# A change to a kernel

A Trainium2 kernel in raw Bass. Each change is traced through the code before it is run; then its result is given, and at the end why.

## The inputs

From the reference program:

~~~python
D_MODEL = 1024
BATCH = 1
SEQ = 256
DEPTH = 2
HEAD_DIM = 64
N_HEADS_A = 8
N_HEADS_B = 8
WIDTH_AB = (N_HEADS_A + N_HEADS_B) * HEAD_DIM
IN_AB = 3 * WIDTH_AB + N_HEADS_B
DILATED_CONFIGS = ((128, 1), (512, 4), (2048, 16))
ROPE_THETA = 500000.0
ROPE_DIM = HEAD_DIM // 4
BLOCK = 128
HGRN_EXPAND = 128
N_HEADS_C = D_MODEL // HGRN_EXPAND
HGRN_DK = HGRN_EXPAND
HGRN_DV = D_MODEL // N_HEADS_C
HGRN_CHUNK = 64
D_FF = 2816
N_EXPERTS = 8
TOP_K = 2
D_FF_EXPERT = 3584
N_EVEN = (DEPTH + 1) // 2
N_ODD = DEPTH // 2
EPS = 1e-6
kernel_name = "hybrid_dilated_fox_hgrn2_moe"
_drawn_inputs = setup_inputs
def setup_inputs(seed: int = 0) -> dict:
    key = jax.random.key(seed)
    ks = jax.random.split(key, 20)
    def w(k, shape, fan_in):
        return jax.random.normal(k, shape, jnp.float32) * fan_in ** -0.5
    def gain(k, shape):
        return 1.0 + 0.02 * jax.random.normal(k, shape, jnp.float32)
    x = jax.random.normal(ks[0], (BATCH, SEQ, D_MODEL), jnp.float32)
    offsets = jax.random.randint(ks[1], (BATCH, 1), 0, 4096, dtype=jnp.int32)
    positions = offsets + jnp.arange(SEQ, dtype=jnp.int32)[None, :]
    return {
        "x": x,
        "positions": positions,
        "norm_mix": gain(ks[2], (DEPTH, D_MODEL)),
        "norm_ffn": gain(ks[3], (DEPTH, D_MODEL)),
        "w_in_ab": w(ks[4], (N_EVEN, D_MODEL, IN_AB), D_MODEL),
        "fgate_bias": 3.0 + 0.5 * jax.random.normal(ks[5], (N_EVEN, N_HEADS_B), jnp.float32),
        "w_out_ab": w(ks[6], (N_EVEN, WIDTH_AB, D_MODEL), WIDTH_AB),
        "w_in_c": w(ks[7], (N_ODD, D_MODEL, 4 * D_MODEL), D_MODEL),
        "lower_bounds": 0.1 * jax.random.normal(ks[8], (DEPTH, D_MODEL), jnp.float32),
        "gnorm_c": gain(ks[9], (N_ODD, HGRN_DV)),
        "w_out_c": w(ks[10], (N_ODD, D_MODEL, D_MODEL), D_MODEL),
        "w_gate_ffn": w(ks[11], (N_EVEN, D_MODEL, D_FF), D_MODEL),
        "w_up_ffn": w(ks[12], (N_EVEN, D_MODEL, D_FF), D_MODEL),
        "w_down_ffn": w(ks[13], (N_EVEN, D_FF, D_MODEL), D_FF),
        "router": w(ks[14], (N_ODD, D_MODEL, N_EXPERTS), D_MODEL),
        "w_gate_moe": w(ks[15], (N_ODD, N_EXPERTS, D_MODEL, D_FF_EXPERT), D_MODEL),
        "w_up_moe": w(ks[16], (N_ODD, N_EXPERTS, D_MODEL, D_FF_EXPERT), D_MODEL),
        "w_down_moe": w(ks[17], (N_ODD, N_EXPERTS, D_FF_EXPERT, D_MODEL), D_FF_EXPERT),
        "norm_final": gain(ks[18], (D_MODEL,)),
    }
def setup_inputs(seed=0):
    import zlib
    import numpy as np
    out = dict(_drawn_inputs(seed))
    spreads = {}
    factors = {}
    for name, (base, spread) in spreads.items():
        noise = np.random.default_rng([zlib.crc32(name.encode()), seed]).standard_normal(out[name].shape)
        drawn = base * np.exp(spread * noise) if base else spread * noise
        out[name] = __import__('jax').numpy.asarray(drawn.astype(out[name].dtype))
    for name, factor in factors.items():
        out[name] = (out[name] * factor).astype(out[name].dtype)
    return out
~~~

## The kernel

This version passes the check below. Parts that the changes do not touch are left out, as marked.

~~~python
from contextlib import ExitStack
import numpy as np
import concourse.bass as bass
from concourse import mybir
ALU = mybir.AluOpType
ACT = mybir.ActivationFunctionType
F32 = mybir.dt.float32
F32R = mybir.dt.float32r
I32 = mybir.dt.int32
U32 = mybir.dt.uint32
AX_X = mybir.AxisListType.X
P = 128
SEQ = 256
T = SEQ // P
D = 1024
KD = D // P
HD = 64
NHA = 8
NHB = 8
NH = NHA + NHB
# ... lines 21 to 30 left out
RAW = 6
SPLIT = 3
CHUNK_F = 2048
WORK = 4
# ... lines 35 to 38 left out
def shape_constants():
    c = np.zeros((P, C_END), np.float32)
    c[:, C_ID:C_ID + P] = np.eye(P)
    half = ROPE_DIM // 2
# ... lines 43 to 63 left out
    onehot = np.zeros((NHB, NHB, SEQ), np.float32)
# ... lines 65 to 69 left out
    for n, w in enumerate(LEVELS):
# ... lines 71 to 82 stand in the diff
          gnorm_c, w_out_c, w_gate_ffn, w_up_ffn, w_down_ffn, router, w_gate_moe, w_up_moe,
# ... lines 84 to 105 left out
        for half in range(2):
# ... lines 107 to 109 left out
    C_ORDER = (2, 3, 0, 1, 4, 5, 6, 7)
# ... lines 111 to 133 left out
    position = {key: n for n, (key, _) in enumerate(stream)}
    N0 = len(stream)
    PER_ITEM = 3 * GE
# ... lines 137 to 142 stand in the diff
        sems = {}
        def sem(name):
            if name not in sems:
                sems[name] = ctx.enter_context(nc.semaphore(name))
            return sems[name]
# ... lines 148 to 163 left out
        XN = sb("XN", [P, T, D])
        raw = sb("raw", [P, RAW, CHUNK_F])
        hi_lo = sb("hi_lo", [P, SPLIT, 2, CHUNK_F], F32R)
        xt = sb("xt", [P, 4096], F32R)
        hT = sb("hT", [P, 2, 2, 512], F32R)
        with ExitStack() as before:
            def sb1(name, shape, dt=F32):
                return before.enter_context(nc.sbuf_tensor(name, shape, dt))
# ... lines 172 to 177 stand in the diff
        ye = sb("ye", [P, D])
# ... lines 179 to 191 stand in the diff
        gain = {"mix0": 0, "mix1": KD, "ffn0": 2 * KD, "ffn1": 3 * KD}
        NORMS = ["mix0", "ffn0", "mix1", "ffn1", "final"]
# ... lines 194 to 207 stand in the diff
            return sem(f"bank_full{i}")
        def bank_free(i):
            return sem(f"bank_free{i}")
        def evacuated(eng, key):
            b, use = work.where[key]
            eng.wait_ge(bank_free(b), use)
        def product(eng, key):
# ... lines 215 to 220 stand in the diff
        def split_high(act, key):
            n = position[key]
            act.wait_ge(full(n % RAW), 32 * (n // RAW + 1))
            if before_in_slot[key] is not None:
                act.wait_ge(*done_at[before_in_slot[key]])
            nc.scalar.activation(parts_of(key)[0], raw[:, n % RAW, :], ACT.Copy).then_inc(sem("split_hi"), 1)
        def split_low(dve, key):
            n = position[key]
            dve.wait_ge(sem("split_hi"), n + 1)
            nc.vector.tensor_tensor(parts_of(key)[1], raw[:, n % RAW, :], parts_of(key)[0].bitcast(F32),
                                    ALU.subtract).then_inc(sem("split_lo"), 1)
# ... lines 232 to 236 left out
        item_keys += [("ht", GE - 1)] + [("y", n) for n in range(4)]
# ... lines 238 to 244 stand in the diff
            return sem(f"expert_full{n % BANKS_E}"), i * USES + (n // BANKS_E + 1)
# ... lines 246 to 271 left out
        def passes(eng, items):
            items(0)
            eng.wait_ge(sem("overflow_ready"), 1)
            more = eng.value_load(overflow[0:1, 0:1], min_val=0, max_val=1)
# ... lines 276 to 282 stand in the diff
        VC = A[3][:, :].rearrange("p (t n) -> p t n", t=T)
        SG = A[4][:, :].rearrange("p (t n) -> p t n", t=T)
# ... lines 285 to 291 left out
            return LV[:, n % 2], LV[:, n % 2]
# ... lines 293 to 300 stand in the diff
            def transposed(src, name, ready):
# ... lines 302 to 316 left out
            def half_used(last, key):
                halves_used[0] += 1
                last.then_inc(sem("half_used"), 1)
                done_at[key] = (sem("half_used"), halves_used[0])
            def three(out, stationary, moving, start, stop):
                (sh, sl), (mh, ml) = stationary, moving
# ... lines 323 to 329 stand in the diff
                    w = [v.rearrange("p (k n) -> p k n", k=4) for v in split(key)]
                    for j in range(4):
                        for k in range(4):
                            x_ = [v[:, 4 * half + k, :] for v in (HTH, HTL)]
                            last = three(banks[j][0][:, 0:SEQ], [v[:, k, P * j:P * j + P] for v in w], x_,
# ... lines 335 to 361 stand in the diff
                for c in range(2):
# ... lines 363 to 382 left out
            last.then_inc(bank_full(b), 1)
            project_T("ab", 0, "qa")
            project_T("ab", 1, "ka")
            project("ab", 2, "va")
            for n, name in enumerate(("qa", "ka")):
                for jj in range(2):
# ... lines 389 to 422 stand in the diff
                last.then_inc(bank_full(b), 1)
            def values(h):
                evacuated(pe, ("p", h))
                if h % NHA == 0:
# ... lines 427 to 447 stand in the diff
            for g in range(FG + 1):
                if g < FG:
                    banks = [claim(("gu", g, t)) for t in range(T)]
# ... lines 451 to 466 left out
                if g > 0:
# ... lines 468 to 477 left out
                    done_at[("ff", i, 2)] = (sem("down_used"), i + 1)
# ... lines 479 to 486 stand in the diff
                        for jj in range(4):
                            evacuated(pe, (f"q{half}", jj))
                        pe.wait_ge(sem("kc_ready"), 1)
                    else:
# ... lines 491 to 497 stand in the diff
                            else:
                                hh, t = 2 * g + i // 2, i % 2
                                lhs, rhs = kk[:, hh, P * t:P * t + P], qq[:, hh, P * t:P * t + P]
# ... lines 501 to 513 stand in the diff
                        if t == 0:
                            last = nc.tensor.matmul(o, AT[:, i, 0, :], VC[:, 0, P * h:P * h + P], start=True, stop=True)
                        else:
                            nc.tensor.matmul(o, AX_[:, i, :], VC[:, 0, P * h:P * h + P], start=True, stop=False)
# ... lines 518 to 523 stand in the diff
            pe.wait_ge(sem("wr_in"), 16)
            ps, b = claim("router")
# ... lines 526 to 614 left out
            def items(p):
                with pe.Fori(0, NE // 2 - 1) as m:
                    for u in range(2):
                        item(m * 2 + (NE * p + u), u, False)
                item(NE * p + NE - 2, 0, False)
                item(NE * p + NE - 1, 1, True)
            passes(pe, items)
        @block.sync
        def _(sp):
# ... lines 624 to 637 left out
            def items(p):
                for kind, g, n in PASS_START:
                    sp.wait_ge(sem("split_lo"), p * NE * PER_ITEM + N0 + n - RAW + 1)
                    load(N0 + n, expert_parts(kind, 0, g))
                def item(i, e, last):
                    for g in range(GE):
                        for kind, gg, n in item_splits(i, g, last):
                            sp.wait_ge(sem("split_lo"), n + (N0 - RAW + 1))
                            off = item_splits(0, g, last)
                            place = N0 + [q for k_, g_, q in off if (k_, g_) == (kind, gg)][0]
                            load(place, expert_parts(kind, e + gg // GE, gg % GE))
                with sp.Fori(0, NE // 2 - 1) as m:
                    for u in range(2):
                        item(m * 2 + (NE * p + u), m * 2 + u, False)
                item(NE * p + NE - 2, NE - 2, False)
                item(NE * p + NE - 1, NE - 1, True)
            passes(sp, items)
            for t in range(T):
                sp.wait_ge(sem("out_ready"), t + 1)
                sp.dma_start(out[0, P * t:P * t + P, :], XN[:, t, :]).then_inc(sem("out_done"), 16)
            sp.wait_ge(sem("out_done"), 16 * T)
        @block.gpsimd
# ... lines 660 to 665 stand in the diff
                    evacuated(pool, (f"g{c}", t))
                    sgv = SG[:, t, 512 * c:512 * c + 512].rearrange("p (h n) -> p h n", h=4)
                    nc.gpsimd.tensor_tensor(sgv, sgv, gnorm[:, :].unsqueeze(1).to_broadcast([P, 4, P]),
                                            ALU.mult).then_inc(sem("gate_ready"), 1)
        @block.scalar
        def _(act):
# ... lines 672 to 678 left out
            act.dma_start(onehot, c_onehot).then_inc(sem("onehot_in"), 16)
# ... lines 680 to 692 left out
            def evacuate_T(name, g):
                for j in range(KD // 2):
                    ps, b = product(act, (name, j))
                    if g is None:
                        nc.scalar.activation(HTH[:, 2 * j:2 * j + 2, :], ps[:, :].rearrange("p (u q) -> p u q", u=2),
                                             ACT.Copy).then_inc(sem("xt_high"), 1)
                    else:
                        for kk in range(2):
                            k = 2 * j + kk
                            last = nc.scalar.activation(HTH[:, k, :], ps[:, 256 * kk:256 * kk + 256], ACT.Copy,
                                                        scale=vec_cols[:, g + k:g + k + 1])
# ... lines 704 to 709 stand in the diff
            norm(0, (sem("x_in"), 16))
            evacuated(act, "vecs")
            evacuate_T("mix0", gain["mix0"])
            def copy_T(name, dst, scale, func=ACT.Copy):
                for j in range(4):
# ... lines 715 to 724 stand in the diff
            act.wait_ge(sem("fox_abs"), 1)
            nc.scalar.activation(fox[:, 3, :], fox[:, 3, :], ACT.Exp, scale=-1.0).then_inc(sem("fox_exp"), 1)
            act.wait_ge(sem("fox_exp"), 1)
# ... lines 728 to 744 stand in the diff
                    act.wait_ge(sem("max_ready"), h + 1)
                    for t in range(T):
                        s_ = S[h % SRING][:, P * t:P * t + P * (t + 1)]
# ... lines 748 to 761 stand in the diff
# ... lines 762 to 764 left out
            for g in range(FG + 1):
                if g > 0:
                    ps, b = product(act, ("ht", g - 1))
                    nc.scalar.activation(hT[:, (g - 1) % 2, 0, :], ps[:, :], ACT.Copy).then_inc(sem("hT_high"), 1)
# ... lines 769 to 795 left out
            high("c", C_ORDER[4], 0)
            act.wait_ge(sem("f_ready"), 1)
            nc.scalar.activation(BC[:, :, :], BC[:, :, :], ACT.Ln).then_inc(sem("logf_ready"), 1)
# ... lines 799 to 817 stand in the diff
                    if n >= 3:
                        act.wait_ge(*done_at[("level", half, n - 2)])
                    elif half == 1:
                        act.wait_ge(*done_at[("level", 0, NLV - (1 if (NLV - n) % 2 else 0))])
                    for r in range(2):
                        width = P if n == 1 else LEVELS[n - 2]
                        dst, src = (v.rearrange("p h (m side z) -> p (h m) side z", side=2, z=width)[:, :, r, :]
# ... lines 825 to 830 stand in the diff
# ... lines 831 to 904 left out
            def items(p):
                if p:
                    pass_start(p, PASS_START)
                with act.Fori(0, NE // 2 - 1) as m:
                    for u in range(2):
                        item(m * 2 + (NE * p + u), u, False)
                item(NE * p + NE - 2, 0, False)
                item(NE * p + NE - 1, 1, True)
# ... lines 913 to 916 left out
        def _(dve):
            count = [0]
            def link(ins):
                count[0] += 1
                ins.then_inc(sem("dve_chain"), 1)
                dve.wait_ge(sem("dve_chain"), count[0])
# ... lines 923 to 932 left out
            def evacuate_T(name, g):
                for j in range(KD // 2):
                    b, _ = work.where[(name, j)]
# ... lines 936 to 948 left out
            def low(*key):
                split_low(dve, key)
# ... lines 951 to 979 left out
            nc.vector.tensor_copy(vec_cols[:, :], ps[:, 0:6 * KD]).then_inc(bank_free(b), 1)
            evacuated(dve, "vecs")
            norm(0)
# ... lines 983 to 989 stand in the diff
            nc.vector.scalar_tensor_tensor(fox[:, 3, :], fox[:, 2, :], -1.0, fox[:, 2, :], ALU.mult, ALU.max)\
                .then_inc(sem("fox_abs"), 1)
            link(nc.vector.tensor_scalar(fox[:, 2, :], fox[:, 2, :], 0.0, None, ALU.min))
            link(nc.vector.memset(fox[:, 4, :], 1.0))
# ... lines 994 to 1008 stand in the diff
                    ps, b = product(dve, (name, t))
                    nc.vector.tensor_copy(dst[:, t, c0:c0 + 512], ps[:, :]).then_inc(bank_free(b), 1)
            low("ab", 1, 1)
# ... lines 1012 to 1014 left out
            copy_tokens("va", V, 0)
            rotate("qa", 0)
# ... lines 1017 to 1033 stand in the diff
                    if h >= SRING:
                        dve.wait_ge(bank_full(work.where[("p", h - SRING)][0]), work.where[("p", h - SRING)][1])
                    ps, b = product(dve, ("s", h))
                    m = score_mask["a" if h < NHA else "b"]
                    for t in range(T):
                        at = slice(P * t, P * t + P * (t + 1))
# ... lines 1040 to 1044 left out
                    nc.vector.tensor_scalar(small[:, MX + 2 * h:MX + 2 * h + 2], small[:, MX + 2 * h:MX + 2 * h + 2],
                                            -1.0, None, ALU.mult).then_inc(sem("max_ready"), 1)
                if 1 <= i <= NH:
# ... lines 1048 to 1050 left out
                    for t in range(T):
                        s_ = S[h % SRING][:, P * t:P * t + P * (t + 1)]
                        last = nc.vector.tensor_scalar(s_, s_, small[:, RI + 2 * h + t:RI + 2 * h + t + 1], None, ALU.mult)
# ... lines 1054 to 1062 stand in the diff
            nc.vector.tensor_copy(level_mask[:, :, :], level_words).then_inc(sem("level_masks"), 1)
# ... lines 1064 to 1067 left out
            for g in range(FG + 1):
                if g > 0:
                    b, _ = work.where[("ht", g - 1)]
# ... lines 1071 to 1077 left out
                if g < FG:
                    for t in range(T):
                        b, _ = work.where[("gu", g, t)]
# ... lines 1081 to 1112 left out
            nc.vector.tensor_scalar(KC[:, :, :], BC[:, :, :], -1.0, 1.0, ALU.mult, ALU.add).then_inc(sem("kc_ready"), 1)
            dve.wait_ge(sem("kc_ready"), 1)
            nc.vector.tensor_scalar(BC[:, :, :], BC[:, :, :], 2.0 ** -63, None, ALU.max).then_inc(sem("f_ready"), 1)
            low("c", C_ORDER[3], 1)
# ... lines 1117 to 1132 stand in the diff
                                                    ALU.mult, ALU.add)
# ... lines 1134 to 1157 left out
            def scale_operands(half, n):
                width = P if n == 1 else LEVELS[n - 2]
                for r, src in enumerate((KC, QC)):
                    dst, sv = (v.rearrange("p h (m side z) -> p (h m) side z", side=2, z=width)[:, :, r, :]
# ... lines 1162 to 1167 stand in the diff
                    nc.vector.tensor_copy(AX_, ps[:, :].rearrange("p (h q) -> p h q", h=4)).then_inc(bank_free(b), 1)
                    return
                for g in range(2):
# ... lines 1171 to 1179 left out
                    last.then_inc(bank_free(b), 1)
                evacuated(dve, ("lv", half, n, 1))
            dve.wait_ge(sem("level_masks"), 1)
            for half in range(2):
# ... lines 1184 to 1189 stand in the diff
                for n in range(1, NLV + 1):
                    dve.wait_ge(sem("decay_ready"), half * NLV + n)
                    if n < NLV:
# ... lines 1193 to 1198 stand in the diff
                    evacuated(dve, ("hgrn_o", half, t))
            heads = XN[:, :, :].rearrange("p t (h n) -> p (t h) n", n=P)
# ... lines 1201 to 1204 left out
            nc.vector.tensor_scalar(hm, hm, 1.0 / P, EPS, ALU.mult, ALU.add).then_inc(sem("head_ms"), 1)
# ... lines 1206 to 1313 left out
            def items(p):
                if p:
                    pass_start(p, PASS_START)
                with dve.Fori(0, NE // 2 - 1) as m:
                    for u in range(2):
                        item(m * 2 + (NE * p + u), u, False)
                item(NE * p + NE - 2, 0, False)
                item(NE * p + NE - 1, 1, True)
                for n in range(4):
                    dve.wait_ge(*e_read(("y", n), NE * p + NE - 1))
# ... lines 1324 to 1349 left out
~~~

## The check

Each version is built for the chip and then run in the instruction-level simulator with its race detector on. The run must end, and the outputs must be finite and agree with the reference within bounds. A version can fail by a data race, a semaphore race, a deadlock, NaN or inf, wrong values, a read of memory that it has not written, or a refusal by the build. The simulator fills memory that was never written with NaN and refuses most reads of bytes that still belong to an earlier tile. The race detector takes semaphore waits and drains, with what follows from them, as order. Queue order serves between TensorE's matmuls and transposes, except in the row-tile case below; on another engine it does not order a compute instruction's write after an earlier compute instruction's read, whatever the distance. It also counts as data races, when nothing orders them, two engines on one PSUM bank and 32-partition quadrant, reads included; two matmuls from different row tiles of one tiling mode into one bank and quadrant; and two Pool instructions in which different Q7 cores both read or both write the same 16 partitions, the cores being counted from each operand's start partition. A wait on an engine's compute instruction covers its earlier compute instructions. Most reads of SBUF or PSUM bytes last written under another tensor's name are refused, padding included.

## Change 1, to the kernel above

~~~diff
--- before.py
+++ after.py
@@ -71,12 +71,13 @@
         level[:, n, :] = (s // (2 * w) == t // (2 * w)) & (s % (2 * w) < w) & (t % (2 * w) >= w)
     return {"c_float": c, "c_onehot": onehot, "c_level": level}
 class Turns:
-    def __init__(self, n):
-        self.n, self.at, self.used, self.where = n, 0, [0] * n, {}
+    def __init__(self, n, first=0, where=None):
+        self.n, self.first, self.at, self.used = n, first, 0, {}
+        self.where = {} if where is None else where
     def take(self, key):
-        place = self.at % self.n
+        place = self.first + self.at % self.n
         self.at += 1
-        self.used[place] += 1
+        self.used[place] = self.used.get(place, 0) + 1
         self.where[key] = (place, self.used[place])
         return self.where[key]
 def trunk(nc, x, positions, norm_mix, norm_ffn, w_in_ab, fgate_bias, w_out_ab, w_in_c, lower_bounds,
@@ -137,6 +138,7 @@
     assert PER_ITEM % RAW == 0
     ITEM_POS = 5
     work = Turns(WORK)
+    side = Turns(4, WORK, work.where)
     with ExitStack() as ctx:
         def sb(name, shape, dt=F32):
             return ctx.enter_context(nc.sbuf_tensor(name, shape, dt))
@@ -172,6 +174,7 @@
             A = [sb1(f"A{i}", [P, 2048]) for i in range(5)]
             arena = sb1("arena", [P, 3072])
             hbuf = sb1("hbuf", [P, 2, T * 256])
+            gate_rows = sb1("gate_rows", [P, SEQ], F32R)
         hi_lo_e = sb("hi_lo_e", [P, SPLIT, 2, CHUNK_F], F32R)
         sel = sb("sel", [P, T, P])
         selT = sb("selT", [P, 2, T * P])
@@ -179,13 +182,15 @@
         hexp = sb("hexp", [P, 2, 256])
         HTH, HTL = (xt[:, 2048 * m:2048 * m + 2048].rearrange("p (k q) -> p k q", k=KD) for m in range(2))
         XE = xt[:, :].rearrange("p (par m k q) -> p par m k q", par=2, m=2, k=KD)
-        onehot = A[3][0:NHB, 0:2048].rearrange("p (h q) -> p h q", h=NHB)
+        onehot = A[1][0:NHB, 0:2048].rearrange("p (h q) -> p h q", h=NHB)
+        gate_cols = hT[:, :, :, :].rearrange("p a b q -> p (a b q)").rearrange("p (h q) -> p h q", h=NHB)
         rope = arena[:, 0:6 * SEQ].rearrange("p (a q) -> p a q", a=6)
         fox = arena[0:NHB, 6 * SEQ:12 * SEQ].rearrange("p (a q) -> p a q", a=6)
         level_words = A[4][:, 0:len(LEVELS) * P].bitcast(I32).rearrange("p (n q) -> p n q", q=P)
         pos_i = A[4][:, 0:SEQ].bitcast(I32)
         psum = [ctx.enter_context(nc.psum_tensor(f"work{i}", [P, 512], F32)) for i in range(WORK)]
         acc = [ctx.enter_context(nc.psum_tensor(f"acc{i}", [P, 512], F32)) for i in range(4)]
+        psum += acc
         ident = consts[:, C_ID:C_ID + P]
         perm = consts[:, C_PERM:C_PERM + P]
         score_mask = {"a": consts[:, C_MA:C_MA + 3 * P], "b": consts[:, C_MB:C_MB + 3 * P]}
@@ -194,14 +199,17 @@
         SS, MS, RS = 0, 2, 4
         MX, SM, RI = 8, 40, 72
         LBC, OML = 104, 112
-        QK = {"qa": A[0][:, 0:1024], "ka": A[0][:, 1024:2048], "qb": A[1][:, 0:1024], "kb": A[1][:, 1024:2048]}
-        QK = {n: v.rearrange("p (j q) -> p j q", j=4) for n, v in QK.items()}
+        Q = {"a": A[0][:, :].rearrange("p (j s q) -> p j s q", s=2, q=SEQ),
+             "b": A[1][:, :].rearrange("p (j s q) -> p j s q", s=2, q=SEQ)}
+        K = {"a": A[3][:, 0:1024].rearrange("p (j q) -> p j q", q=SEQ),
+             "b": A[3][:, 1024:2048].rearrange("p (j q) -> p j q", q=SEQ)}
+        RAW_ROT = {"qa": hbuf[:, :, :].rearrange("p a (j q) -> p (a j) q", q=SEQ), "ka": K["a"]}
         V = A[2][:, :].rearrange("p (t n) -> p t n", t=T)
         SRING = 4
         S = [A[4][:, 384 * i:384 * i + 384] for i in range(SRING)]
         PT = [XN[:, 0, 0:384], XN[:, 0, 384:768], XN[:, 1, 0:384]]
         cosT, sinT = rope[:, 0, :], rope[:, 1, :]
-        rtmp = hbuf[:, 0, :]
+        rtmp = A[4][:, 1536:2048]
         def full(i):
             return sem(f"raw_full{i}")
         def bank_full(i):
@@ -215,6 +223,9 @@
             b, use = work.where[key]
             eng.wait_ge(bank_full(b), use)
             return psum[b], b
+        def product_of(key):
+            b, use = work.where[key]
+            return bank_full(b), use
         NLV = len(LEVELS) + 1
         def parts_of(key):
             return hi_lo[:, split_slot[key], 0, :], hi_lo[:, split_slot[key], 1, :]
@@ -238,7 +249,7 @@
         assert len(item_keys) % BANKS_E == 0
         USES = len(item_keys) // BANKS_E
         item_at = {key: n for n, key in enumerate(item_keys)}
-        ebank = psum + [acc[2], acc[3]]
+        ebank = psum[0:WORK] + [acc[2], acc[3]]
         ybank = [acc[0], acc[1]]
         def e_full(key, i):
             n = item_at[key]
@@ -276,7 +287,7 @@
             with eng.If(more > 0):
                 items(1)
         def filled(b):
-            return bank_full(b), work.used[b]
+            return bank_full(b), (work if b < WORK else side).used[b]
         done_at = {}
         moe = {}
         BC, KC, QC = (A[i][:, :].rearrange("p (h q) -> p h q", h=NHC) for i in range(3))
@@ -293,8 +304,8 @@
         block = ctx.enter_context(nc.Block())
         @block.tensor
         def _(pe):
-            def claim(key):
-                b, use = work.take(key)
+            def claim(key, turns=work):
+                b, use = turns.take(key)
                 if use > 1:
                     pe.wait_ge(bank_free(b), use - 1)
                 return psum[b], b
@@ -323,7 +334,7 @@
                 nc.tensor.matmul(out, sh, mh, start=start, stop=False, skip_group_check=True)
                 nc.tensor.matmul(out, sh, ml, start=False, stop=False, skip_group_check=True)
                 return nc.tensor.matmul(out, sl, mh, start=False, stop=stop, skip_group_check=True)
-            def project_T(name, c, out_name):
+            def project_T_steps(name, c, out_name):
                 banks = [claim((out_name, j)) for j in range(4)]
                 for half in range(2):
                     key = (name, c, half)
@@ -335,27 +346,36 @@
                                          half == k == 0, half == 1 and k == 3)
                         if half:
                             last.then_inc(bank_full(banks[j][1]), 1)
-                    if not half:
-                        half_used(last, key)
-                done_at[key] = filled(banks[3][1])
+                            if j == 3:
+                                done_at[key] = filled(banks[3][1])
+                        elif j == 3:
+                            half_used(last, key)
+                        yield
             def token_product(key, half, outs, start_k, stop):
                 w = [v.rearrange("p (k n) -> p k n", k=4) for v in split(key)]
-                lasts = []
                 for t in range(T):
                     for k in range(4):
                         x_ = [v[:, 4 * half + k, P * t:P * t + P] for v in (HTH, HTL)]
                         last = three(outs[t], x_, [v[:, k, :] for v in w], half == k == 0, half == 1 and k == 3)
                     yield last
-            def project(name, c, out_name):
+            def project_steps(name, c, out_name):
                 banks = [claim((out_name, t)) for t in range(T)]
                 for half in range(2):
                     key = (name, c, half)
                     for t, last in enumerate(token_product(key, half, [b[0][:, :] for b in banks], 0, 0)):
                         if half:
                             last.then_inc(bank_full(banks[t][1]), 1)
-                    if not half:
-                        half_used(last, key)
-                done_at[key] = filled(banks[1][1])
+                            if t == T - 1:
+                                done_at[key] = filled(banks[t][1])
+                        elif t == T - 1:
+                            half_used(last, key)
+                        yield
+            def project_T(name, c, out_name):
+                for _ in project_T_steps(name, c, out_name):
+                    pass
+            def project(name, c, out_name):
+                for _ in project_steps(name, c, out_name):
+                    pass
             def out_project(name, frees, sums):
                 if frees:
                     pe.wait_ge(sem("acc_free"), frees)
@@ -389,34 +409,31 @@
                     evacuated(pe, (name, 2 * jj))
                     evacuated(pe, (name, 2 * jj + 1))
                     ps, b = claim(("rot", name, jj))
-                    nc.tensor.matmul(ps[:, :], perm, QK[name][:, 2 * jj:2 * jj + 2, :],
+                    nc.tensor.matmul(ps[:, :], perm, RAW_ROT[name][:, 2 * jj:2 * jj + 2, :],
                                      start=True, stop=True).then_inc(bank_full(b), 1)
-            project_T("ab", 3, "qb")
-            project_T("ab", 4, "kb")
-            project("ab", 5, "vb")
             def scores(h):
-                kind, j, r = ("a" if h < NHA else "b"), (h % NHA) // 2, HD * (h % 2)
-                q, k = QK["q" + kind][r:r + HD, j, :], QK["k" + kind][r:r + HD, j, :]
+                kind = "a" if h < NHA else "b"
+                q, k = Q[kind][:, (h % NHA) // 2, h % 2, :], K[kind][:, (h % NHA) // 2, :]
                 if h == 0:
                     pe.wait_ge(sem("rope_ready"), 4)
+                    pe.wait_ge(sem("queries_cleared"), 2)
                 if h == NHA:
                     for n in ("qb", "kb"):
                         for jj in range(4):
                             evacuated(pe, (n, jj))
                     pe.wait_ge(sem("fox_ready"), 1)
-                ps, b = claim(("s", h))
+                ps, b = claim(("s", h), side)
                 for t in range(T):
                     o = ps[:, P * t:P * t + P * (t + 1)]
                     last = nc.tensor.matmul(o, q[:, P * t:P * t + P], k[:, 0:P * (t + 1)],
                                             start=True, stop=(kind == "a"))
                     if kind == "b":
-                        e = onehot[:, h - NHA, :]
-                        nc.tensor.matmul(o, fox[:, 0, P * t:P * t + P], e[:, 0:P * (t + 1)], start=False, stop=False)
-                        last = nc.tensor.matmul(o, e[:, 0:P], fox[:, 1, 0:P * (t + 1)], start=False, stop=True)
+                        last = nc.tensor.matmul(o, gate_rows[:, P * t:P * t + P], gate_cols[:, h - NHA, 0:P * (t + 1)],
+                                                start=False, stop=True)
                 last.then_inc(bank_full(b), 1)
             def probs_T(h):
                 pe.wait_ge(sem("probs_ready"), h + 1)
-                ps, b = claim(("p", h))
+                ps, b = claim(("p", h), side)
                 s = S[h % SRING]
                 for n, blk in enumerate((s[:, 0:P], s[:, P:2 * P], s[:, 2 * P:3 * P])):
                     last = nc.tensor.transpose(ps[:, P * n:P * n + P], blk, ident)
@@ -427,21 +444,33 @@
                     for t in range(T):
                         evacuated(pe, ("va" if h < NHA else "vb", t))
                 pair = h // 2
-                if h % 2 == 0 and pair >= 4:
-                    pe.wait_ge(sem("ot_ready"), pair - 3)
-                o = acc[pair % 4][HD * (h % 2):HD * (h % 2) + HD, 0:SEQ]
+                if h % 2 == 0:
+                    claim(("o", pair), side)
+                b = work.where[("o", pair)][0]
+                o = psum[b][HD * (h % 2):HD * (h % 2) + HD, 0:SEQ]
                 pt = PT[h % 3]
                 nc.tensor.matmul(o, V[:, 0, HD * h:HD * h + HD], pt[:, 0:2 * P], start=True, stop=False)
-                nc.tensor.matmul(o[:, P:2 * P], V[:, 1, HD * h:HD * h + HD], pt[:, 2 * P:3 * P],
-                                 start=False, stop=True).then_inc(sem("values_done"), 1)
+                last = nc.tensor.matmul(o[:, P:2 * P], V[:, 1, HD * h:HD * h + HD], pt[:, 2 * P:3 * P],
+                                        start=False, stop=True)
+                last.then_inc(bank_full(b) if h % 2 else sem("even_values"), 1)
+            def later_projections():
+                yield from project_T_steps("ab", 3, "qb")
+                yield from project_T_steps("ab", 4, "kb")
+                yield from project_steps("ab", 5, "vb")
+            pieces = later_projections()
             for i in range(NH + 3):
                 if i < NH:
                     scores(i)
+                if i < 10:
+                    for _ in range(2):
+                        next(pieces, None)
                 if 2 <= i < NH + 2:
                     probs_T(i - 2)
                 if i >= 3:
                     values(i - 3)
-            pe.wait_ge(sem("ot_ready"), NH // 2)
+            assert next(pieces, "done") == "done"
+            for pair in range(NH // 2):
+                evacuated(pe, ("o", pair))
             out_project("oab", 0, 0)
             transposed(XN, "ffn0", (sem("xn_ready"), 4))
             pe.wait_ge(sem("acc_free"), 4)
@@ -479,8 +508,10 @@
             transposed(XN, "mix1", (sem("xn_ready"), 6))
             for c, name in ((2, "f0"), (3, "f1"), (0, "q0"), (1, "q1")):
                 project_T("c", c, name)
-            for c, name in ((4, "v0"), (5, "v1"), (6, "g0"), (7, "g1")):
-                project("c", c, name)
+            def c_pieces():
+                for c, name in ((4, "v0"), (5, "v1"), (6, "g0"), (7, "g1")):
+                    yield from project_steps("c", c, name)
+            pieces = c_pieces()
             for half in range(2):
                 for n in range(len(LEVELS) + 2):
                     if n == 0:
@@ -491,7 +522,7 @@
                         pe.wait_ge(sem("level_ready"), half * NLV + n)
                     kk, qq = level_operands(half, n)
                     for g in range(1 if n == 1 else 2):
-                        ps, b = claim(("lv", half, n, g))
+                        ps, b = claim(("lv", half, n, g), side)
                         for i in range(4):
                             if n == 1:
                                 lhs, rhs = kk[:, i, 0:P], qq[:, i, P:2 * P]
@@ -501,13 +532,14 @@
                             last = nc.tensor.matmul(ps[:, P * i:P * i + P], lhs, rhs, start=True, stop=True)
                         last.then_inc(bank_full(b), 1)
                     done_at[("level", half, n)] = filled(b)
+                    next(pieces, None)
                 evacuated(pe, ("lv", half, 1, 0))
                 for g in range(2):
                     evacuated(pe, ("lv", half, NLV, g))
                 for t in range(T):
                     evacuated(pe, (f"v{half}", t))
                 for t in range(T):
-                    ps, b = claim(("hgrn_o", half, t))
+                    ps, b = claim(("hgrn_o", half, t), side)
                     for i in range(4):
                         o = ps[:, P * i:P * i + P]
                         h = 4 * half + i
@@ -518,6 +550,7 @@
                             last = nc.tensor.matmul(o, AT[:, i, 1, :], VC[:, 1, P * h:P * h + P], start=False, stop=True)
                     last.then_inc(bank_full(b), 1)
                 done_at[("at", half)] = filled(b)
+            assert next(pieces, "done") == "done"
             transposed(XN, "hgrn_out", (sem("hgrn_ready"), 1))
             out_project("oc", 8, 4)
             transposed(XN, "ffn1", (sem("xg_ready"), 1))
@@ -660,6 +693,11 @@
         def _(pool):
             for b in range(BANKS_E):
                 pool.sem_inc(sem(f"expert_free{b}"), 1)
+            nc.gpsimd.memset(A[0][:, :], 0.0).then_inc(sem("queries_cleared"), 1)
+            nc.gpsimd.memset(gate_rows[:, :].bitcast(F32), 0.0).then_inc(sem("gates_cleared"), 1)
+            nc.gpsimd.memset(hT[:, :, :, :].bitcast(F32), 0.0).then_inc(sem("gates_cleared"), 1)
+            pool.wait_ge(sem("onehot_placed"), 2)
+            nc.gpsimd.memset(A[1][:, :], 0.0).then_inc(sem("queries_cleared"), 1)
             pool.wait_ge(sem("gnorm_in"), 16)
             for c in range(2):
                 for t in range(T):
@@ -704,6 +742,10 @@
                         last.then_inc(sem("xt_high"), 1)
             def high(*key):
                 split_high(act, key)
+            act.wait_ge(sem("onehot_in"), 16)
+            act.wait_ge(sem("gates_cleared"), 2)
+            for r in (0, 32):
+                nc.scalar.activation(gate_cols[r:r + NHB], onehot, ACT.Copy).then_inc(sem("onehot_placed"), 1)
             high("ab", 0, 0)
             high("ab", 0, 1)
             high("ab", 1, 0)
@@ -715,10 +757,10 @@
                     ps, b = product(act, (name, j))
                     nc.scalar.activation(dst[:, j, :], ps[:, 0:SEQ], func, scale=scale).then_inc(bank_free(b), 1)
             high("ab", 1, 1)
-            copy_T("qa", QK["qa"], HD ** -0.5)
+            copy_T("qa", RAW_ROT["qa"], HD ** -0.5)
             high("ab", 2, 0)
             high("ab", 2, 1)
-            copy_T("ka", QK["ka"], 1.0)
+            copy_T("ka", K["a"], 1.0)
             high("ab", 3, 0)
             act.wait_ge(sem("angle_ready"), 1)
             nc.scalar.activation(rope[:, 0:2, :], rope[:, 2:4, :], ACT.Sin).then_inc(sem("trig_ready"), 1)
@@ -728,17 +770,33 @@
             nc.scalar.activation(fox[:, 3, :], fox[:, 3, :], ACT.Ln, bias=1.0).then_inc(sem("fox_ln"), 1)
             high("ab", 3, 1)
             high("ab", 4, 0)
-            high("ab", 4, 1)
-            copy_T("qb", QK["qb"], HD ** -0.5)
-            high("ab", 5, 0)
-            high("ab", 5, 1)
-            copy_T("kb", QK["kb"], 1.0)
-            high("oab", 0, 0)
-            high("oab", 0, 1)
-            high("oab", 1, 0)
+            def queries_b(j):
+                ps, b = product(act, ("qb", j))
+                nc.scalar.activation(Q["b"][0:HD, j, 0, :], ps[0:HD, 0:SEQ], ACT.Copy, scale=HD ** -0.5)
+                nc.scalar.activation(Q["b"][HD:P, j, 1, :], ps[HD:P, 0:SEQ], ACT.Copy, scale=HD ** -0.5)\
+                    .then_inc(bank_free(b), 1)
+            def keys_b(j):
+                ps, b = product(act, ("kb", j))
+                nc.scalar.activation(K["b"][:, j, :], ps[:, 0:SEQ], ACT.Copy).then_inc(bank_free(b), 1)
+            def beside_head(i):
+                if i == 2:
+                    high("ab", 4, 1)
+                    act.wait_ge(sem("queries_cleared"), 2)
+                if i in (2, 3):
+                    queries_b(2 * i - 4)
+                    queries_b(2 * i - 3)
+                if i == 4:
+                    high("ab", 5, 0)
+                if i == 6:
+                    high("ab", 5, 1)
+                if i in (6, 7):
+                    keys_b(2 * i - 12)
+                    keys_b(2 * i - 11)
+                if i in (8, 9, 10):
+                    high("oab", *((0, 0), (0, 1), (1, 0))[i - 8])
             def head_pair_out(pair):
-                act.wait_ge(sem("values_done"), 2 * pair + 2)
-                nc.scalar.activation(HTH[:, pair, :], acc[pair % 4][:, 0:SEQ], ACT.Copy).then_inc(sem("out_high"), 1)
+                ps, b = product(act, ("o", pair))
+                nc.scalar.activation(HTH[:, pair, :], ps[:, 0:SEQ], ACT.Copy).then_inc(sem("out_high"), 1)
             for i in range(NH + 5):
                 if i < NH:
                     h = i
@@ -748,14 +806,18 @@
                         nc.scalar.activation(s_, s_, ACT.Exp, bias=small[:, MX + 2 * h + t:MX + 2 * h + t + 1],
                                              accum_out=small[:, SM + 2 * h + t:SM + 2 * h + t + 1])\
                             .then_inc(sem("exp_ready"), 1)
+                if i >= 5 and i % 2 == 1:
+                    head_pair_out((i - 5) // 2)
                 if 2 <= i < NH + 2:
                     h = i - 2
                     if h >= 3:
-                        act.wait_ge(sem("values_done"), h - 2)
+                        if h % 2:
+                            act.wait_ge(sem("even_values"), (h - 3) // 2 + 1)
+                        else:
+                            act.wait_ge(*product_of(("o", (h - 3) // 2)))
                     ps, b = product(act, ("p", h))
                     nc.scalar.activation(PT[h % 3], ps[:, 0:3 * P], ACT.Copy).then_inc(bank_free(b), 1)
-                if i >= 5 and i % 2 == 1:
-                    head_pair_out((i - 5) // 2)
+                beside_head(i)
             act.dma_start(level_words, c_level).then_inc(sem("level_in"), 16)
             high("oab", 1, 1)
             high("ff", 0, 0)
@@ -799,19 +861,18 @@
             high("c", C_ORDER[4], 1)
             copy_T("q1", QC[:, 4:8, :], P ** -0.5)
             high("c", C_ORDER[5], 0)
-            high("c", C_ORDER[5], 1)
-            high("c", C_ORDER[6], 0)
-            high("c", C_ORDER[6], 1)
-            high("c", C_ORDER[7], 0)
-            high("c", C_ORDER[7], 1)
-            for c in range(2):
+            def gates(c):
                 for t in range(T):
                     ps, b = product(act, (f"g{c}", t))
                     nc.scalar.activation(SG[:, t, 512 * c:512 * c + 512], ps[:, :], ACT.Silu).then_inc(bank_free(b), 1)
-                if c == 0:
-                    high("oc", 0, 0)
-                    high("oc", 0, 1)
-            high("oc", 1, 0)
+            def beside_level(step):
+                chunk = {2: (C_ORDER[5], 1), 4: (C_ORDER[6], 0), 6: (C_ORDER[6], 1), 8: (C_ORDER[7], 0), 10: (C_ORDER[7], 1)}
+                if step in chunk:
+                    high("c", *chunk[step])
+                if step in (12, 14, 16):
+                    high("oc", *((0, 0), (0, 1), (1, 0))[(step - 12) // 2])
+                if step in (12, 16):
+                    gates((step - 12) // 4)
             for half in range(2):
                 for n in range(1, NLV + 1):
                     act.wait_ge(sem("delta_ready"), half * NLV + n)
@@ -825,6 +886,7 @@
                                     for v in (LV[:, n % 2], DL))
                         last = nc.scalar.activation(dst, src, ACT.Exp, scale=(-1.0, 1.0)[r])
                     last.then_inc(sem("decay_ready"), 1)
+                    beside_level(half * (NLV + 1) + n)
                 for t in range(T):
                     ps, b = product(act, ("hgrn_o", half, t))
                     nc.scalar.activation(XN[:, t, 512 * half:512 * half + 512], ps[:, :], ACT.Copy).then_inc(bank_free(b), 1)
@@ -983,7 +1045,6 @@
             low("ab", 1, 0)
             evacuate_T("mix0", gain["mix0"])
             dve.wait_ge(sem("fox_in"), 16)
-            dve.wait_ge(sem("onehot_in"), 16)
             ps, b = product(dve, "flogit")
             nc.vector.tensor_scalar(fox[:, 2, :], ps[0:NHB, 0:SEQ], fbias[:, 0:1], None, ALU.add).then_inc(bank_free(b), 1)
             evacuated(dve, "flogit")
@@ -994,15 +1055,23 @@
             def rotate(name, n):
                 for jj in range(2):
                     ps, b = product(dve, ("rot", name, jj))
-                    raw = QK[name][:, 2 * jj:2 * jj + 2, :]
-                    rt = rtmp[:, 0:512].rearrange("p (u q) -> p u q", u=2)
+                    raw_ = RAW_ROT[name][:, 2 * jj:2 * jj + 2, :]
+                    rt = rtmp.rearrange("p (u q) -> p u q", u=2)
                     if n == jj == 0:
                         dve.wait_ge(sem("trig_ready"), 1)
-                    link(nc.vector.tensor_tensor(raw, raw, cosT.unsqueeze(1).to_broadcast([P, 2, SEQ]), ALU.mult))
+                    link(nc.vector.tensor_tensor(raw_, raw_, cosT.unsqueeze(1).to_broadcast([P, 2, SEQ]), ALU.mult))
                     nc.vector.tensor_tensor(rt, ps[:, :].rearrange("p (u q) -> p u q", u=2),
                                             sinT.unsqueeze(1).to_broadcast([P, 2, SEQ]), ALU.mult).then_inc(bank_free(b), 1)
                     evacuated(dve, ("rot", name, jj))
-                    nc.vector.tensor_tensor(raw, raw, rt, ALU.add).then_inc(sem("rope_ready"), 1)
+                    if name == "qa":
+                        if jj == 0:
+                            dve.wait_ge(sem("queries_cleared"), 1)
+                        for u in range(2):
+                            rows = slice(HD * u, HD * u + HD)
+                            last = nc.vector.tensor_tensor(Q["a"][rows, 2 * jj:2 * jj + 2, u, :], raw_[rows], rt[rows], ALU.add)
+                    else:
+                        last = nc.vector.tensor_tensor(raw_, raw_, rt, ALU.add)
+                    last.then_inc(sem("rope_ready"), 1)
                     dve.wait_ge(sem("rope_ready"), 2 * n + jj + 1)
             def copy_tokens(name, dst, c0):
                 for t in range(T):
@@ -1017,17 +1086,30 @@
             rotate("ka", 1)
             low("ab", 3, 1)
             low("ab", 4, 0)
-            low("ab", 4, 1)
             dve.wait_ge(sem("fox_ln"), 1)
+            dve.wait_ge(sem("onehot_placed"), 2)
             link(nc.vector.tensor_tensor(fox[:, 2, :], fox[:, 2, :], fox[:, 3, :], ALU.subtract))
             link(nc.vector.tensor_tensor_scan(fox[:, 0, :], fox[:, 4, :], fox[:, 2, :], 0.0, ALU.mult, ALU.add))
-            nc.vector.tensor_scalar(fox[:, 1, :], fox[:, 0, :], -1.0, None, ALU.mult).then_inc(sem("fox_ready"), 1)
-            low("ab", 5, 0)
-            low("ab", 5, 1)
-            low("oab", 0, 0)
-            low("oab", 0, 1)
-            copy_tokens("vb", V, 512)
-            low("oab", 1, 0)
+            link(nc.vector.tensor_copy(gate_rows[0:NHB, :], fox[:, 0, :]))
+            link(nc.vector.tensor_tensor(gate_rows[32:32 + NHB, :], fox[:, 0, :], gate_rows[0:NHB, :].bitcast(F32), ALU.subtract))
+            link(nc.vector.tensor_scalar(fox[:, 1, :], gate_rows[0:NHB, :].bitcast(F32), -1.0, None, ALU.mult))
+            link(nc.vector.tensor_scalar(fox[:, 5, :], gate_rows[32:32 + NHB, :].bitcast(F32), -1.0, None, ALU.mult))
+            for r, part in ((64, 1), (96, 5)):
+                nc.vector.tensor_copy(gate_rows[r:r + NHB, :], fox[:, 4, :])
+                last = nc.vector.tensor_tensor(gate_cols[r:r + NHB], gate_cols[0:NHB].bitcast(F32),
+                                               fox[:, part, :].unsqueeze(1).to_broadcast([NHB, NHB, SEQ]), ALU.mult)
+            last.then_inc(sem("fox_ready"), 1)
+            def beside_head(i):
+                if i == 2:
+                    low("ab", 4, 1)
+                if i == 4:
+                    low("ab", 5, 0)
+                if i == 6:
+                    low("ab", 5, 1)
+                if i in (8, 9, 10):
+                    low("oab", *((0, 0), (0, 1), (1, 0))[i - 8])
+                if i == 10:
+                    copy_tokens("vb", V, 512)
             for i in range(NH + 5):
                 if i < NH:
                     h = i
@@ -1054,9 +1136,11 @@
                     last.then_inc(sem("probs_ready"), 1)
                 if i >= 4 and (i - 4) % 2 == 1:
                     pair = (i - 4) // 2
+                    b = work.where[("o", pair)][0]
                     dve.wait_ge(sem("out_high"), pair + 1)
-                    nc.vector.tensor_tensor(HTL[:, pair, :], acc[pair % 4][:, 0:SEQ], HTH[:, pair, :].bitcast(F32),
-                                            ALU.subtract).then_inc(sem("ot_ready"), 1)
+                    nc.vector.tensor_tensor(HTL[:, pair, :], psum[b][:, 0:SEQ], HTH[:, pair, :].bitcast(F32),
+                                            ALU.subtract).then_inc(bank_free(b), 1)
+                beside_head(i)
             low("oab", 1, 1)
             low("ff", 0, 0)
             dve.wait_ge(sem("level_in"), 16)
@@ -1117,16 +1201,6 @@
             low("c", C_ORDER[4], 0)
             low("c", C_ORDER[4], 1)
             low("c", C_ORDER[5], 0)
-            low("c", C_ORDER[5], 1)
-            low("c", C_ORDER[6], 0)
-            copy_tokens("v0", VC, 0)
-            low("c", C_ORDER[6], 1)
-            low("c", C_ORDER[7], 0)
-            copy_tokens("v1", VC, 512)
-            low("c", C_ORDER[7], 1)
-            low("oc", 0, 0)
-            low("oc", 0, 1)
-            low("oc", 1, 0)
             dve.wait_ge(sem("logf_ready"), 1)
             for h in range(NHC):
                 last = nc.vector.tensor_tensor_scan(BC[:, h, :], consts[:, C_RST:C_RST + SEQ], BC[:, h, :], 0.0,
@@ -1162,6 +1236,14 @@
                                for v in (LV[:, n % 2], src[:, 4 * half:4 * half + 4, :]))
                     last = nc.vector.tensor_tensor(dst, dst, sv, ALU.mult)
                 last.then_inc(sem("level_ready"), 1)
+            def beside_level(step):
+                chunk = {2: (C_ORDER[5], 1), 4: (C_ORDER[6], 0), 6: (C_ORDER[6], 1), 8: (C_ORDER[7], 0), 10: (C_ORDER[7], 1)}
+                if step in chunk:
+                    low("c", *chunk[step])
+                if step in (12, 14, 16):
+                    low("oc", *((0, 0), (0, 1), (1, 0))[(step - 12) // 2])
+                if step in (4, 8):
+                    copy_tokens(f"v{step // 8}", VC, 512 * (step // 8))
             def select(half, n):
                 if n == 1:
                     ps, b = product(dve, ("lv", half, 1, 0))
@@ -1184,6 +1266,7 @@
                 for jj in range(4):
                     evacuated(dve, (f"q{half}", jj))
                 if half == 1:
+                    beside_level(NLV + 1)
                     dve.wait_ge(*done_at[("at", 0)])
                     dve.wait_ge(sem("decay_ready"), NLV)
                 delta(half, 1)
@@ -1193,6 +1276,7 @@
                         delta(half, n + 1)
                     scale_operands(half, n)
                     select(half, n - 1)
+                    beside_level(half * (NLV + 1) + n)
                 select(half, NLV)
             for half in range(2):
                 for t in range(T):
~~~

### Trace

1. Hunks in order.
   - `Turns` gains `first`/`where`; `side` hands out PSUM banks 4..7 (`psum += acc`).
   - New `gate_rows` (1 KiB per partition); `gate_cols` is a view of hT; onehot moves from A[3] to A[1].
   - Q, K and RAW_ROT are re-placed over A[0], A[1], A[3] and hbuf; `rtmp` moves to A[4][:,1536:2048].
   - Added `product_of`; `ebank` uses psum[0:WORK]; `filled` picks a ring.
   - PE: projections become generators. "qb", "kb", "vb" run inside the head loop, "v0".."g1" inside the level loop. "s", "p", "o", "lv" and "hgrn_o" claim `side`. `values_done`/`ot_ready` give way to `even_values`, bank_full and bank_free.
   - Pool: memsets counted by `queries_cleared` and `gates_cleared`.
   - ACT and DVE: onehot placement, gate build, `beside_head`, `beside_level`.

2. Start-up clears. Pool clears A[0] (queries_cleared 1), gate_rows and hT (gates_cleared 2), then waits `onehot_placed` 2 before clearing A[1]. ACT waits `onehot_in` 16 and `gates_cleared` 2 before copying onehot to partitions 0 and 32. Could the A[1] clear destroy onehot while it is read? `pool.wait_ge(sem("onehot_placed"), 2)` covers both copies. `Q["a"]` is written after queries_cleared 1, and `queries_b` after 2.

3. Gate algebra. Rows 0..7 hold F high and 32..39 F low; 64.. and 96.. hold ones. Columns hold onehot, onehot, -high·onehot and -low·onehot. The 128-row product gives F(t) - F(s), and the remaining rows are zero. DVE inputs start in one quadrant: gate_cols[0:NHB] with fox, both at partition 0. Each dependent write is linked, and `fox_ready` follows the last.

4. Rotation. `raw_[rows]` and `rt[rows]` start at 0 or 64 together. Q's layout is 4·2·256 = 2048 columns, so the zero half masks the other head of K. `rtmp` starts at 1536, where S ends (4·384). No overlap.

5. Side ring. Claims run s0→4, s1→5, s2→6, p0→7, s3→4, p1→5, o0→6, s4→7, p2→4, s5→5, p3→6. Does p3 at i=5 deadlock on o0? o0's bank is freed by DVE at its i=5, after `out_high` 1. ACT gives that at its i=5 in `head_pair_out(0)`, placed before the PT copy, and it needs values(1), issued by PE at i=4. s5 precedes p3 on PE, so max_ready 6 arrives. The chain moves. o1→7 is followed four claims later by p5, with the same shape. At the tail, p14 reuses p12, p15 reuses s15 and o7 reuses p13; all are freed in time.

6. PT reuse. For h=3, even_values 1 is values(0). For h=4, `product_of(("o", 0))` is values(1). Both match h-3.

7. Piece counts. Heads: 8+8+4 = 20 steps against 10·2 calls, and the 21st call ends the generator. qb runs at i=0..3, kb at i=4..7, vb at i=8..9. ACT evacuates qb at i=2,3 and kb at i=6,7, before the reused banks are claimed at i=4 and i=8. Taking chunks to reuse split slots three apart, `high("ab",4,1)` at i=2 needs (3,0), done at PE i=1, and (5,0) at i=4 needs (3,1), done at i=3. The allocation of slots is left out.

8. The moved projections read the transposed activations: `x_ = [v[:, 4 * half + k, :] for v in (HTH, HTL)]`. HTH and HTL are views of xt holding the mix0 transpose. Who else writes xt during the head loop? ACT does: `nc.scalar.activation(HTH[:, pair, :], ps[:, 0:SEQ], ...)` in `head_pair_out`. DVE does too: `nc.vector.tensor_tensor(HTL[:, pair, :], ...)`. In the earlier version all six projections were issued before the head loop, so values_done covered their reads by PE order. Now the reads extend to i=9.

9. By hand, pair 0. ACT at i=5 calls `head_pair_out(0)`. Its waits are max_ready 6, which needs s5, and bank_full of o0, which needs values(1) from PE i=4. PE at i=5 issues scores(5) and then two pieces, kb steps 10 and 11 of the 20, counted from 0. These are kb half 0, j=2 and j=3, reading HTH[:, 0..3]. They come after s5 on PE and before p3. Does any ACT wait cover them? s5's bank_full was incremented before them, and values(1) is earlier still. Nothing else shown waits on them: ACT `high("ab",5,0)` at i=4 needs the qb half, done at i=3. Does PE wait on ACT before them? scores(5) claims bank 5, freed by the p1 copy at ACT i=3. Neither side orders the pair. ACT's write of HTH[:,0,:] races PE's read of it.

10. DVE's write of HTL[:,0,:] at i=5 waits only for out_high 1, so it races the same reads.

11. Later trips. PE p3 waits for o0's bank_free, so pieces from i=6 on follow the overwrite of pair 0. vb half 0 at i=8 then reads k=0..3, with k=0 and k=1 already holding attention output of pairs 0 and 1 (ACT i=5 and 7). Values for heads 8..15 would be wrong even without the race.

12. Level loop. Do similar writes hit xt there? hgrn_o goes to XN, and VC and SG go to A[3] and A[4]. Where LV, DL and AT lie is left out. Taking seven levels, there are 18 calls for 16 steps; v0 is done at step 3 and copied at 4, v1 at step 7 and copied at 8, g0 at 11 and evacuated at 12, g1 at 15 and evacuated at 16. The lv banks alternate with `select(half, n-1)`. No fault is visible.

13. Other `side` hand-offs. Before `out_project("oab")` every ("o", pair) is evacuated, and p15 was awaited in values(15). lv claims follow the wait on xn_ready 6. Both are ordered.

14. Weighing. The overwrite of xt while "kb" and "vb" are still to be projected is structural. The unordered ACT write against PE's kb reads at i=5 is met first, by a detector that looks at order and not timing. Wrong values would come only later. No earlier deadlock or build refusal appears in the printed lines. The forecast is a data race on xt.

Verdict before the run: it fails with a data race (chance of passing: 4 in 100).

### Result

The version failed with a data race.

~~~text
RaceCondition: Single-core race (core 0)
WRITE(xt) without proper synchronization with prior op READ(xt) which is PE instruction #437, but this WRITE is only synchronized with PE instructions through #422.
Prior Instruction I-552 :  PE Matmult out=[dt.float32@work3_set:[[512, 128], [1, 256]]] in=[dt.float32r@xt_set:[[4096, 128], [1, 256]], dt.float32r@hi_lo_set+10624:[[12288, 128], [1, 128]]] start_tensor_calc=False stop_tensor_calc=False tile_size=(128, 128) tile_position=(0, 0) 
Current Instruction I-11475 : ACT Activation wait:S[bank_full6]>=2 out=[dt.float32r@xt_set:[[4096, 128], [1, 256]]] in=[dt.float32@acc2_set:[[512, 128], [1, 256]], 0, 1, 0] func=ActivationFunctionType.Copy  update:S[out_high]++1
~~~

## Trying a fix

Steps 8 and 9 found it: PE #437 is the "kb" half 0, j=3 read of HTH[:, 0, :], I-11475 the pair 0 write. Its bank_full6 >= 2 reaches only PE #422. All 20 pieces must precede values(1), in PE iteration 4; delaying the write would hold o0's bank.

~~~diff
--- before.py
+++ after.py
@@ -462,6 +462,6 @@
                 if i < NH:
                     scores(i)
-                if i < 10:
-                    for _ in range(2):
+                if i < 5:
+                    for _ in range(4):
                         next(pieces, None)
                 if 2 <= i < NH + 2:
@@ -780,17 +780,15 @@
                 nc.scalar.activation(K["b"][:, j, :], ps[:, 0:SEQ], ACT.Copy).then_inc(bank_free(b), 1)
             def beside_head(i):
-                if i == 2:
+                if i == 1:
                     high("ab", 4, 1)
                     act.wait_ge(sem("queries_cleared"), 2)
-                if i in (2, 3):
-                    queries_b(2 * i - 4)
-                    queries_b(2 * i - 3)
-                if i == 4:
+                    for j in range(4):
+                        queries_b(j)
+                if i == 2:
                     high("ab", 5, 0)
-                if i == 6:
+                if i == 3:
                     high("ab", 5, 1)
-                if i in (6, 7):
-                    keys_b(2 * i - 12)
-                    keys_b(2 * i - 11)
+                    for j in range(4):
+                        keys_b(j)
                 if i in (8, 9, 10):
                     high("oab", *((0, 0), (0, 1), (1, 0))[i - 8])
@@ -1101,9 +1099,9 @@
             last.then_inc(sem("fox_ready"), 1)
             def beside_head(i):
+                if i == 1:
+                    low("ab", 4, 1)
                 if i == 2:
-                    low("ab", 4, 1)
-                if i == 4:
                     low("ab", 5, 0)
-                if i == 6:
+                if i == 3:
                     low("ab", 5, 1)
                 if i in (8, 9, 10):
~~~

Five iterations of four pieces issue all 20 before values(1), so bank_full of o0 covers every HTH and HTL read, and out_high carries that order to DVE. The new risk is a deadlock: "qb" is evacuated at ACT i=1 for PE i=2, "kb" at i=3 for PE i=4, and each split comes one iteration before its product, taking slots three apart. That chain closes; a fault in left-out lines could still show. Chance of passing: 80 in 100.

The patched version passed the check.

The run shows no unordered pair on xt and no deadlock on the paths it executed; the patched version was not run on a chip. The patch cures the fault, giving up overlap of the pieces with iterations 5 to 9. "reaches only PE #422" misreads: `bank_full6` gives values(1), and `max_ready` likely #422. "must precede values(1)" is too strong: it takes the write as staying put with no further wait, and even then ACT's wait for `max_ready` 6 covers PE through scores(5), so pieces ahead of scores(5) would be ordered too. "one iteration before its product" is false for ("ab", 4, 1) and ("ab", 5, 0): two. Slots three apart is a guess.

## Why change 1 failed

The deciding rule comes from the message and the check: a write needs semaphore order after a read on another engine. Before the change PE issued every projection ahead of the head loop, so ACT's wait on `values_done` covered their reads of xt.

A chip could be harmed: the Trainium skill's architecture page calls unsynchronised access to one memory by independent engines a real hazard.

The trace in hindsight. The forecast before the run was right. Step 9 decided it, and the message bears it out. The result settles the doubt whether a wait in left-out lines orders the pair: none does. Step 10 (DVE's HTL write) and step 11 (vb at i=8 reading pairs 0 and 1 from k=0 and k=1) were not reached by the failing run. The patched version has neither, since all 20 pieces are issued before values(1), on which the first write to HTH waits. Step 7 took the slot allocation as three apart; offset 10624 fits, placing ("ab", 4, 0) in slot 2. Step 12 assumed seven levels and unseen places for LV, DL and AT.

To carry over. When projections are moved into a later loop, list the buffers they still read and every write to them in that loop, aliased views included. Then check that each such write is ordered after the last moved read of the bytes it overwrites, by waits that lead back to that read or to a compute instruction the same engine issues later, and not just after its own input.
